# A change to a kernel

A Trainium2 kernel in raw Bass. Each change is traced through the code before it is run; then its result is given, and at the end why.

## The inputs

From the reference program:

~~~python
D_MODEL = 1024
BATCH = 1
SEQ = 256
DEPTH = 2
CHUNK = 64
QBLK = 128
EPS = 1e-6
A_HEADS = 8
A_HEAD_DIM = 64
A_WIDTH = A_HEADS * A_HEAD_DIM
A_DECAY_LORA = 64
A_AAA_LORA = 64
A_GATE_LORA = 128
A_GN_EPS = 64e-5
A_DECAY_SCALE = 0.6065306597126334
A_SHIFT_COLS = 3 * A_WIDTH + A_DECAY_LORA + A_AAA_LORA + A_GATE_LORA
A_SPLIT_POINTS = (A_WIDTH, 2 * A_WIDTH, 3 * A_WIDTH, 3 * A_WIDTH + A_DECAY_LORA,
                  3 * A_WIDTH + A_DECAY_LORA + A_AAA_LORA)
B_HEADS = 8
B_HEAD_DIM = 64
B_WIDTH = B_HEADS * B_HEAD_DIM
C_HEADS = 4
C_QK_DIM = 64
C_V_DIM = 2 * C_QK_DIM
C_QK_COLS = C_HEADS * 2 * C_QK_DIM
C_WIDTH = C_HEADS * C_V_DIM
ROPE_THETA = 500000.0
C_ROT_DIMS = C_QK_DIM // 4
N_BRANCHES = 3
D_FF = 2816
CONV_WIDTH = 3
GROUP_POINTS = (A_SHIFT_COLS,
                A_SHIFT_COLS + 3 * B_WIDTH,
                A_SHIFT_COLS + 3 * B_WIDTH + 2 * C_QK_COLS + C_WIDTH)
IN_COLS = GROUP_POINTS[2] + N_BRANCHES * D_MODEL
def setup_inputs(seed: int = 0) -> dict:
    key = jax.random.key(seed)
    ks = iter(jax.random.split(key, 40))
    nrm = lambda shape, scale: scale * jax.random.normal(next(ks), shape, jnp.float32)
    L, D = DEPTH, D_MODEL
    return {
        'x': nrm((BATCH, SEQ, D), 1.0),
        'norm_mix_g': 1.0 + nrm((L, D), 0.02),
        'norm_ffn_g': 1.0 + nrm((L, D), 0.02),
        'w_in': nrm((L, D, IN_COLS), D ** -0.5),
        'rwkv_mu': jax.random.uniform(next(ks), (L, A_SHIFT_COLS), jnp.float32),
        'rwkv_w0': nrm((L, A_WIDTH), 0.5),
        'rwkv_w_up': nrm((L, A_DECAY_LORA, A_WIDTH), 0.5 * A_DECAY_LORA ** -0.5),
        'rwkv_a0': nrm((L, A_WIDTH), 0.5),
        'rwkv_a_up': nrm((L, A_AAA_LORA, A_WIDTH), 0.5 * A_AAA_LORA ** -0.5),
        'rwkv_g_up': nrm((L, A_GATE_LORA, A_WIDTH), A_GATE_LORA ** -0.5),
        'rwkv_k_k': 0.85 + nrm((L, A_WIDTH), 0.05),
        'rwkv_k_a': 1.0 + nrm((L, A_WIDTH), 0.05),
        'rwkv_r_k': nrm((L, A_HEADS, A_HEAD_DIM), 0.1),
        'rwkv_ln_w': 1.0 + nrm((L, A_WIDTH), 0.02),
        'rwkv_ln_b': nrm((L, A_WIDTH), 0.02),
        'diff_lambda': nrm((L, 4, C_QK_DIM), 0.1),
        'diff_subln_g': 1.0 + nrm((L, C_V_DIM), 0.02),
        'w_branch_a': nrm((L, A_WIDTH, D), A_WIDTH ** -0.5),
        'w_branch_b': nrm((L, B_WIDTH, D), B_WIDTH ** -0.5),
        'w_branch_c': nrm((L, C_WIDTH, D), C_WIDTH ** -0.5),
        'w_out': nrm((L, D, D), D ** -0.5),
        'ffn_w_up': nrm((L, D, 2 * D_FF), D ** -0.5),
        'ffn_conv_w': nrm((L, CONV_WIDTH, 2 * D_FF), CONV_WIDTH ** -0.5),
        'ffn_conv_b': nrm((L, 2 * D_FF), 0.02),
        'ffn_w_down': nrm((L, D_FF, D), D_FF ** -0.5),
        'norm_final_g': 1.0 + nrm((D,), 0.02),
    }
def setup_inputs(seed=0):
    import zlib
    import numpy as np
    out = dict(_drawn_inputs(seed))
    spreads = {}
    factors = {'norm_ffn_g': 2.879,
     'rwkv_k_k': 8.0,
     'rwkv_ln_w': 7.148,
     'rwkv_ln_b': 6.401,
     'diff_lambda': 5.249,
     'diff_subln_g': 4.801,
     'ffn_conv_b': 2.954,
     'norm_final_g': 2.794}
    for name, (base, spread) in spreads.items():
        noise = np.random.default_rng([zlib.crc32(name.encode()), seed]).standard_normal(out[name].shape)
        drawn = base * np.exp(spread * noise) if base else spread * noise
        out[name] = __import__('jax').numpy.asarray(drawn.astype(out[name].dtype))
    for name, factor in factors.items():
        out[name] = (out[name] * factor).astype(out[name].dtype)
    return out
~~~

## The kernel

This version passes the check below. Parts that the changes do not touch are left out, as marked.

~~~python
from contextlib import ExitStack
import concourse.bass as bass
from concourse import mybir
F32 = mybir.dt.float32
F32R = mybir.dt.float32r
F16 = mybir.dt.float16
ALU = mybir.AluOpType
ACT = mybir.ActivationFunctionType
AX = mybir.AxisListType
P = 128
T = 256
D = 1024
KT = D // P
C = 128
HD = 64
AH = 8
CH = 4
BW = 512
BT = BW // P
FT = 2816 // P
SLAB = 1024
RING = 4
AHEAD = 3
DECAY_SCALE = 0.6065306597126334
A_SLABS = 14
DENSE = ([("A", j) for j in range(A_SLABS)]
# ... lines 27 to 33 left out
SLABS = FFN0 + 3 * FT
FU = 4
FTURNS = (FT - 2) // FU
OUTS, OUT_OF = [], {}
# ... lines 38 to 47 left out
BANK = [0, 1, 2, 5] + [(m - 4) % 3 for m in range(4, len(OUTS) - KT)] + [5, 6, 7, 3] * 2
BEFORE = {m: max(p for p in range(m) if BANK[p] == BANK[m]) for m in range(len(OUTS)) if BANK[m] in BANK[:m]}
EMPTIED = {m: OUTS[:m + 1].count(OUTS[m]) for m in range(len(OUTS))}
WORK = [
# ... lines 52 to 57 left out
    ("u1", 1), ("o", 0), ("o", 1), ("mat", 2, "ab"), ("mat", 2, "akb"), ("mat", 3, "ab"), ("mat", 3, "akb"), ("m1",
    2, 16), ("m1", 3, 16), ("dxy", 2, 16), ("dxy", 3, 16), ("m1", 2, 32), ("m1", 3, 32), ("dxy", 2, 32), ("dxy", 3,
    32), ("m1", 2, 64), ("m1", 3, 64), ("dxy", 2, 64), ("dxy", 3, 64), ("rhs0", 2), ("rhs0", 3), ("u0", 2), ("u0",
    3), ("s1", 2), ("s1", 3), ("rhs1", 2), ("rhs1", 3), ("u1", 2), ("u1", 3), ("o", 2), ("o", 3), ("gn1",), ("bz",
    0), ("gn2",), ("btri", 0), ("bz", 1), ("gn3",), ("rope", 0), ("bav", 0), ("btri", 1), ("bz", 2), ("rope", 1),
    ("gn4",), ("bav", 1), ("bz", 3), ("btri", 2), ("bav", 2), ("btri", 3), ("bav", 3), ("cs", 0, 0), ("gsig", 0),
    ("cs", 0, 1), ("gsig", 1), ("ct", 0), ("cs", 1, 0), ("cs", 1, 1), ("cav", 0), ("ct", 1), ("cs", 2, 0), ("cs", 2,
    1), ("cav", 1), ("ct", 2), ("cs", 3, 0), ("cs", 3, 1), ("cav", 2), ("ct", 3), ("cav", 3), ("crms",), ("gsig",
    2), ("gsig", 3), ("xs", 1)]
def placed(text):
    out, rest = [], list(WORK)
    for word in text.split():
        kind, _, span = word[0], word[0], word[1:]
        if kind == "+":
            for _ in range(int(span or 1)):
                out.append(rest.pop(0))
        else:
            first, _, last = span.partition("-")
            out += [(kind, n) for n in range(int(first), int(last or first) + 1)]
    return out + rest
STEPS = placed(
# ... lines 79 to 82 left out
ACT_STEPS = placed(
# ... lines 84 to 89 left out
DVE_STEPS = placed(
# ... lines 91 to 97 left out
TIMES = {}
ORD = {}
for _s in STEPS:
    ORD[_s] = TIMES.get(_s[0], 0)
    TIMES[_s[0]] = ORD[_s] + 1
X_STEP = {s: i for i, s in enumerate(s for s in STEPS if s[0] == "dxy" and s[2] < 64)}
X_STEPS = len(X_STEP)
CF = {"ident": (0, 128), "ones": (128, 128), "bones": (256, 128), "pad0": (384, 128), "triN": (512, 128),
      "onesN": (640, 128), "cos": (768, 256), "sin": (1024, 256), "rowL": (1280, 128), "rowR": (1408, 64),
      "eps": (1472, 1), "gneps": (1473, 1), "kkb": (1474, 1), "one": (1475, 1), "zero": (1476, 1), "quart": (1477, 4)}
NCF = 1482
BASE = 16
LEVELS = (16, 32, 64)
CB = {"maskS": (0, 128), "maskI": (128, 128)}
CB.update({f"level{z}": (256 + 64 * i, 64) for i, z in enumerate(LEVELS[:-1])})
NCB = 256 + 64 * (len(LEVELS) - 1)
PM, _o = {}, 0
for _name, _w in (("g", 8), ("mu", 14), ("w0", 4), ("a0", 4), ("k_k", 4), ("k_a", 4), ("r_k", 4), ("ln_w", 4),
                  ("ln_b", 4), ("subln", 1), ("lam", 4), ("li", 1), ("omli", 1), ("wa_up", 512), ("g_up", 512)):
    PM[_name] = (_o, _w)
    _o += _w
NPM = _o + _o % 2
UPS = PM["wa_up"][0]
X_PART = [slice(0, 2), slice(2, 4), slice(4, 8)]
HALF = [slice(0, SLAB // 2), slice(SLAB // 2, SLAB)]
NPF = 8 + 8 * FT
ACT_OWN = {"turn": 0, "layer": 20}
DVE_OWN = {"turn": 8, "layer": 124}
class Own:
    def __init__(self, eng, sem, counts):
        self.eng, self.sem, self.counts = eng, sem, counts
        self.base, self.n = 0, 0
    def mark(self, ins):
        ins.then_inc(self.sem, 1)
        self.n += 1
        return self.n
    def wait(self, n=None):
        self.eng.wait_ge(self.sem, self.base + (self.n if n is None else n))
def hybrid_blocks(nc, x_t, w_in, mix_in, ffn_in, fin_in, cf_in, cb_in, y_out):
    DEPTH = w_in.shape[0] // SLABS
    with ExitStack() as ctx:
        def sb(name, shape, dt=F32):
            return ctx.enter_context(nc.sbuf_tensor("sb_" + name, shape, dt))
        def sem(name):
            return ctx.enter_context(nc.semaphore(name))
# ... lines 143 to 151 left out
        inv = sb("inv", [P, 6400])
        yf = sb("yf", [P, 2, 4, C])
        qb = sb("qb", [P, BT, T])
        kb = sb("kb", [P, BT, T])
# ... lines 156 to 159 left out
        cf = sb("cf", [P, NCF])
        cb = sb("cb", [P, NCB], F16)
# ... lines 162 to 168 left out
        def cst(name):
            a, n = CF[name]
            return cf[:, a:a + n]
        def unit(i, n=1):
            return rw[:, i * 1024:(i + n) * 1024]
        def tiles(i, n=1):
            return unit(i, n).rearrange("p (c t) -> p c t", t=T)
        R, K, V, KKt, A_, SG = [tiles(i) for i in (0, 1, 2, 4, 5, 6)]
        AR = unit(8, 2).rearrange("p (c h a t) -> p c h a t", c=BT, h=2, a=2)
        SQ, SB = tiles(8), tiles(9)
        PP = rw[:, 10240:10240 + 8 * (C + 1)].rearrange("p (n t) -> p n t", t=C + 1)
        DD, DG = rw[:, 10240:10496], rw[:, 10496:10752]
        Vn = unit(10).rearrange("p (h c) -> p h c", h=2)
        BKn = unit(7).rearrange("p (a c) -> p a c", a=2)
        RHS = rw[:, 6144:6144 + 256].rearrange("p (c n) -> p c n", c=2)
        NU = rw[:, 6400:6400 + 512].rearrange("p (c h n) -> p c h n", c=2, h=2)
        OT = KKt
        GATE_UNIT = (1, 2, 5, 0, 3, 4)
        HF = unit(0, 2).rearrange("p (c t) -> p c t", t=T)
        XSQ = unit(2, 2).rearrange("p (c t) -> p c t", t=T)
        MG = unit(6, 2).rearrange("p (c t) -> p c t", t=T)
        BTMP = unit(8, 2).rearrange("p (b s c t) -> p b s c t", b=2, s=2, t=T)
        TMP = qb[:, 0:2, :]
        UM = unit(8).rearrange("p (s t) -> p s t", s=4)
        CV = unit(9).rearrange("p (s t) -> p s t", s=4)
        ABT = inv[:, 0:2048].rearrange("p (c i n) -> p c i n", c=2, i=4)
        KBT = inv[:, 2048:4096].rearrange("p (c i n) -> p c i n", c=2, i=4)
        X = inv[:, 4096:4608].rearrange("p (c i n) -> p c i n", c=2, i=4)
        Y = inv[:, 4608:5120].rearrange("p (c i n) -> p c i n", c=2, i=4)
        M1 = inv[:, 5120:5632].rearrange("p (c i n) -> p c i n", c=2, i=4)
        BLK = [slice(HD * b, HD * (b + 1)) for b in range(2)]
        OTHER = BLK[::-1]
        QUART = cst("quart")
        BIN = qc[:, 0, :]
        BTMP16 = qc[:, 1, 0:128]
        BA, BX = [kc[:, a:a + 2, :].rearrange("p c t -> p (c t)") for a in (0, 2)]
        BXT = BA
        BOUT = [vc[:, a, :].rearrange("p (n d k) -> p n d k", d=2, k=16) for a in range(2)]
        W1 = AB = [inv[:, a:a + 768].rearrange("p (h n) -> p h n", h=2) for a in (0, 1536)]
        SP = [inv[:, a:a + 768].rearrange("p (h n) -> p h n", h=2) for a in (768, 2304)]
        PARTNER = [tiles(8), tiles(9)]
        PC = inv[:, 2304:3328].rearrange("p (s m n) -> p s m n", s=2, m=2)
        ATC = inv[:, 3328:4352].rearrange("p (s k t) -> p s k t", s=2, k=2)
        OC = inv[:, 4352:5376].rearrange("p (c t) -> p c t", c=CH)
        OSQ = inv[:, 5376:6400].rearrange("p (c t) -> p c t", c=CH)
        psum = ctx.enter_context(nc.psum_tensor("psum", [P, 8, 512], F32))
        bank = [psum[:, i, :] for i in range(8)]
        def banks(b, n=2):
            return psum[:, b:b + n, :]
        def mask(name):
            a, n = CB[name]
            return cb[:, a:a + n]
        def par(name, i=0, n=1):
            a = PM[name][0]
            return pm[:, a + i:a + i + n]
# ... lines 224 to 252 left out
        pe_ = {k: sem("pe_" + k) for k in TIMES
               if k not in ("D", "E", "xs", "gsig", "prepa", "prepb", "rk", "kkn", "kkq", "lora", "gn3", "gn4", "rope",
                            "sel", "sol", "back", "place")}
        act_ = {k: sem("act_" + k) for k in TIMES
                if k not in ("D", "E", "xs", "norm", "prepa", "prepb", "bon", "mat", "m1", "dxy", "rhs0", "s1", "rhs1",
                             "rope", "gsig", "blk", "sol", "place")}
        dve_ = {k: sem("dve_" + k) for k in TIMES
                if k not in ("D", "E", "xs", "norm", "lora", "up", "kkq", "natv", "natk", "u0", "u1", "o", "gsig",
                             "ct", "cav", "blk", "back")}
# ... lines 262 to 268 left out
        def n_of(kind, l, k):
            return l * TIMES[kind] + k
        def n_out(l, m):
            return emptied[OUTS[m]], l * OUTS.count(OUTS[m]) + EMPTIED[m]
        OUT_BV, OUT_CV = OUT_OF[DENSE.index(("Bv", 3))][1], OUT_OF[DENSE.index(("Cv", 3))][1]
        OUT_BK, OUT_CQ, OUT_CK, OUT_O = (OUT_OF[DENSE.index(k)][0] for k in (("Bk", 3), ("Cq", 3), ("Ck", 3), ("O", 0)))
        def ahead_in(split, l, i, n):
            split(None, (n + AHEAD) % RING, l * SLABS + 3 * FU * i + n,
                  l * (16 * SLABS // RING) + (16 * 3 * FU // RING) * i + 16 * ((n + AHEAD) // RING + 1))
        def tap(col, k):
            return pf[:, bass.ds(col + k, 1)]
        def gate(g, c, n=1):
            i = GATE_UNIT[2 * g + c // BT]
            return tiles(i)[:, c % BT:c % BT + n, :]
        def on_diagonal(v):
            src = banks(4).rearrange("p h (k n) -> p (h k) n", n=HD)[:, :, BASE * v:BASE * (v + 1)]
            return BIN.rearrange("p (q k) -> p k q", k=16), src
        def a_tile(j):
            if j < 2:
                return (DD, DG)[j][:, :]
            return (K, R, V)[(j - 2) // BT][:, (j - 2) % BT, :]
        @block.sync
        def _(sp):
            def load_x(b):
                k = X_PART[b]
                sp.dma_start(x[:, k, :], x_t[:, k, :]).then_inc(x_in[b], 16)
# ... lines 295 to 341 left out
        def _(pe):
            def mm(out, lhsT, rhs, start, stop):
                return pe.matmul(out, lhsT, rhs, start=start, stop=stop, skip_group_check=True)
            def after(sig, kind, l, k):
                if k:
                    pe.wait_ge(sig[kind], n_of(kind, l, k))
            def split_mm(out, w, a, start, stop):
                mm(out, w[0], a[0], start, False)
                mm(out, w[0], a[1], False, False)
                return mm(out, w[1], a[0], False, stop)
# ... lines 352 to 384 left out
            def two_slabs(slab, s0_, tiles):
                pe.wait_ge(lo_done, slab + 2)
                for k in range(KT):
                    pe.wait_ge(split_l, tiles + k + 1)
                    for i in range(2):
                        s, cols = (s0_ + i) % RING, slice(k * P, (k + 1) * P)
                        last = split_mm(bank[i][:, 0:T], (hi[:, s, cols], lo[:, s, cols]),
                                        (hh[:, k, :], hl[:, k, :]), k == 0, k == KT - 1)
                        if k == KT - 1:
                            last.then_inc(slab_done, 1)
# ... lines 395 to 411 left out
            def first_slab():
                pe.wait_ge(first_lo, 1)
                for k in range(KT):
                    if k == KT // 2:
                        pe.wait_ge(lo_done, 1)
                    pe.wait_ge(split_l, k + 1)
                    cols = slice(k * P, (k + 1) * P)
                    last = split_mm(bank[0][:, 0:T], (hi[:, 0, cols], lo[:, 0, cols]), (hh[:, k, :], hl[:, k, :]),
                                    k == 0, k == KT - 1)
                last.then_inc(slab_done, 1)
            def norm(n):
                pe.wait_ge(squared, n + 1)
                for c in range(2):
                    mm(bank[4][:, 0:T], cst("ones"), XSQ[:, c, :], c == 0, False)
                for c in range(2):
                    for tok in range(2):
                        last = mm(bank[4][:, T + tok:T + tok + 1], XSQ[:, c, tok * P:(tok + 1) * P],
                                  cst("ones")[:, 0:1], False, c == 1)
                last.then_inc(pe_["norm"], 1)
            def step(l, s):
# ... lines 432 to 596 left out
                elif kind in ("gn1", "gn2"):
                    if kind == "gn1":
                        pe.wait_ge(act_["o"], n_of("o", l, BT))
                        pe.wait_ge(act_["u1"], n_of("u1", l, BT))
                    else:
                        pe.wait_ge(act_["gn1"], n_of("gn1", l, 1))
                    for b in range(2):
                        last = mm(bank[5 + b][:, :], cst("bones"),
                                  unit(4 if kind == "gn1" else 7)[:, b * 512:(b + 1) * 512], True, True)
                    last.then_inc(pe_[kind], 1)
                elif kind == "bz":
                    if c == 0:
                        pe.wait_ge(*n_out(l, OUT_BK))
                        pe.wait_ge(*n_out(l, OUT_BV))
                        pe.wait_ge(act_["o"], n_of("o", l, BT))
                    elif c == 1:
                        pe.wait_ge(act_["gn2"], n_of("gn2", l, 1))
                    else:
                        pe.wait_ge(act_["btri"], n_of("btri", l, c - 1))
                    for k in range(2):
                        for hp in range(2):
                            rows = slice(HD * hp, HD * (hp + 1))
                            last = mm(bank[3 + 2 * j + hp][:, k * T:T + k * P], kb[rows, c, k * P:(k + 1) * P],
                                      qb[rows, c, k * P:T], k == 0, False)
                    last.then_inc(pe_["bz"], 1)
                elif kind == "btri":
                    pe.wait_ge(dve_["bz"], n_of("bz", l, c + 1))
                    for hp in range(2):
                        out = bank[3 + 2 * j + hp]
                        mm(out[:, 0:T + P], cst("triN"), SP[j][:, hp, :], False, False)
                        last = mm(out[:, P:T], cst("onesN"), SP[j][:, hp, T:T + P], False, True)
                    last.then_inc(pe_["btri"], 1)
                elif kind == "bav":
                    pe.wait_ge(dve_["btri"], n_of("btri", l, c + 1))
                    if c:
                        pe.wait_ge(dve_["bav"], l * BT + c)
                    for k in range(2):
                        for hp in range(2):
                            rows, h = slice(HD * hp, HD * (hp + 1)), 2 * c + hp
                            last = mm(bank[7][rows, k * P:T], vb[:, k, h * HD:(h + 1) * HD],
                                      AB[j][:, hp, k * T:T + k * P], k == 0, k == 1)
                    last.then_inc(pe_["bav"], 1)
                elif kind == "cs":
                    h, tt, n, keys = s[1], s[2], ORD[s], P * (s[2] + 1)
                    if n == 0:
                        pe.wait_ge(*n_out(l, OUT_CV))
                        pe.wait_ge(dve_["rope"], n_of("rope", l, 2))
                        pe.wait_ge(act_["btri"], n_of("btri", l, BT))
                    if n >= 2:
                        pe.wait_ge(act_["cs"], n_of("cs", l, n - 1))
                    for m in range(2):
                        rows, out = slice(HD * m, HD * (m + 1)), bank[3 + 2 * (n % 2) + m]
                        mm(out[:, 0:keys], qc[rows, h, tt * P:(tt + 1) * P], kc[rows, h, 0:keys], True, False)
                    for m in range(2):
                        rows, out = slice(HD * m, HD * (m + 1)), bank[3 + 2 * (n % 2) + m]
                        last = mm(out[:, keys - 64:keys], cst("rowL")[rows, :], cst("rowR")[rows, :], False, True)
                    last.then_inc(pe_["cs"], 1)
                elif kind == "ct":
                    h = c
                    pe.wait_ge(dve_["cs"], n_of("cs", l, 2 * h + 2))
                    if h == 0:
                        pe.wait_ge(dve_["bav"], l * BT + BT)
                    after(act_, "cav", l, h)
                    for n, (tt, b) in enumerate(((0, 0), (1, 0), (1, 1))):
                        last = pe.transpose(bank[7][:, n * P:(n + 1) * P], PC[:, tt, 0, b * P:(b + 1) * P],
                                            cst("ident"))
                    last.then_inc(pe_["ct"], 1)
                elif kind == "cav":
                    h = c
# ... lines 666 to 676 left out
            def ffn_up(l, t, u, slab, s0_, first):
                for which in range(2):
                    s = (s0_ + which) % RING
                    pe.wait_ge(lo_done, slab + (which + 1))
                    if not first:
                        pe.wait_ge(up_scaled, l * 2 * FT + 2 * t + (which - 3))
                    for k in range(KT):
                        cols = slice(k * P, (k + 1) * P)
                        last = split_mm(bank[2 * (u % 2) + which][:, 0:T], (hi[:, s, cols], lo[:, s, cols]),
                                        (hh[:, k, :], hl[:, k, :]), k == 0, k == KT - 1)
                    last.then_inc(slab_done, 1)
            def ffn_down(l, t, u, slab, s, first, last=False):
                pe.wait_ge(lo_done, slab + 1)
                pe.wait_ge(prod_l, l * FT + t + 1)
                for c in range(KT):
                    cols = slice(c * P, (c + 1) * P)
                    out = split_mm(bank[4 + c // 2][:, (c % 2) * T:(c % 2 + 1) * T], (hi[:, s, cols], lo[:, s, cols]),
                                   (oh[:, u % 2, :], ol[:, u % 2, :]), first and c % 2 == 0, False)
                    if c == KT - 1:
                        out.then_inc(slab_done, 1)
                    elif last and c % 2:
                        out.then_inc(down_done, 1)
# ... lines 699 to 724 left out
        def _(act):
            own = Own(act, act_own_s, ACT_OWN)
            def load_parameters(l):
                act.dma_start(pm[:, 0:UPS], mix_in[l, :, 0:UPS]).then_inc(mix_in_s, 16)
                if l:
                    act.dma_start(pm[:, UPS:], mix_in[l, :, UPS:]).then_inc(ups_in_s, 16)
            def do(out, in_, func, scale=1.0, bias=0.0, **kw):
                return act.activation(out, in_, func, scale=scale, bias=bias, **kw)
            def split(m, s, used, landed):
                act.wait_ge(raw_in[s], landed)
                if used is not None:
                    act.wait_ge(slab_done, used)
                do(hi[:, s, :], raw[:, s, :], ACT.Copy).then_inc(hi_done, 1)
            def ahead(l, n):
                split(n + AHEAD, (n + AHEAD) % RING, l * SLABS + n if n else None,
                      l * (16 * SLABS // RING) + 16 * ((n + AHEAD) // RING + 1))
            def hi_merged(l, cp):
                pair = slice(2 * cp, 2 * cp + 2)
                act.wait_ge(merged, l * (KT // 2) + cp + 1)
                do(oh[:, pair, :], MG[:, pair, :], ACT.Copy).then_inc(merged_h, 1)
# ... lines 745 to 772 left out
            def square(b):
                do(XSQ[:, 2 * b:2 * b + 2, :], x[:, 2 * b:2 * b + 2, :], ACT.Square).then_inc(square_done, 1)
            def norm(n, b=4, w=T + 2):
                act.wait_ge(pe_["norm"], n + 1)
                own.mark(do(rs[:, 0:w], bank[b][:, 0:w], ACT.Ln, scale=1.0 / D, bias=cst("eps")))
                own.wait()
                do(rs[:, 0:w], rs[:, 0:w], ACT.Exp, scale=-0.5).then_inc(rms_inv, 1)
            def step(l, s):
# ... lines 781 to 892 left out
                elif kind == "gn1":
                    act.wait_ge(dve_["gn1"], n_of("gn1", l, 1))
                    do(unit(7), unit(4), ACT.Square).then_inc(act_["gn1"], 1)
                elif kind == "gn2":
                    act.wait_ge(pe_["gn2"], n_of("gn2", l, 1))
                    for b in range(2):
                        own.mark(do(unit(6)[:, b * 512:(b + 1) * 512], bank[5 + b][:, :], ACT.Ln, scale=1.0 / HD,
                                    bias=cst("gneps")))
                    own.wait()
                    do(unit(6), unit(6), ACT.Exp, scale=-0.5).then_inc(act_["gn2"], 1)
                elif kind == "gn3":
                    act.wait_ge(dve_["gn2"], n_of("gn2", l, 1))
                    for c in range(BT):
                        ins = do(OT[:, c, :], OT[:, c, :], ACT.Identity, scale=par("ln_w", c), bias=par("ln_b", c))
                    ins.then_inc(act_["gn3"], 1)
                elif kind == "gn4":
                    act.wait_ge(dve_["gn3"], n_of("gn3", l, 1))
                    do(oh[:, 0:BT, :], OT, ACT.Copy).then_inc(act_["gn4"], 1)
                elif kind == "bz":
                    act.wait_ge(pe_["bz"], n_of("bz", l, c + 1))
                    own.mark(do(W1[j][:, :, :], banks(3 + 2 * j)[:, :, 0:T + P], ACT.Abs))
                    own.wait()
                    own.mark(do(W1[j][:, :, :], W1[j][:, :, :], ACT.Exp, scale=-1.0))
                    own.wait()
                    do(W1[j][:, :, :], W1[j][:, :, :], ACT.Ln, bias=cst("one")).then_inc(act_["bz"], 1)
                elif kind == "btri":
                    act.wait_ge(pe_["btri"], n_of("btri", l, c + 1))
                    do(AB[j][:, :, :], banks(3 + 2 * j)[:, :, 0:T + P], ACT.Exp).then_inc(act_["btri"], 1)
                elif kind == "bav":
                    act.wait_ge(pe_["bav"], n_of("bav", l, c + 1))
                    do(oh[:, BT + c, :], bank[7][:, 0:T], ACT.Copy).then_inc(act_["bav"], 1)
                elif kind == "cs":
                    n, keys = ORD[s], P * (s[2] + 1)
                    f = 28 + 12 * (n % 2)
                    act.wait_ge(dve_mid["cs"], n_of("cs", l, n + 1))
                    for m in range(2):
                        ins = do(PC[:, n % 2, m, 0:keys], bank[3 + 2 * (n % 2) + m][:, 0:keys], ACT.Exp,
                                 scale=HD ** -0.5, bias=small[:, f + 2 + m:f + 3 + m],
                                 accum_out=small[:, f + 4 + m:f + 5 + m])
                    ins.then_inc(act_["cs"], 1)
                elif kind == "ct":
                    act.wait_ge(pe_["ct"], n_of("ct", l, c + 1))
                    do(ATC[:, c % 2, 0, :], bank[7][:, 0:T], ACT.Copy)
                    do(ATC[:, c % 2, 1, P:T], bank[7][:, T:T + P], ACT.Copy).then_inc(act_["ct"], 1)
                elif kind == "cav":
                    act.wait_ge(pe_["cav"], n_of("cav", l, c + 1))
                    do(OC[:, c, :], bank[7][:, 0:T], ACT.Copy)
                    do(OSQ[:, c, :], bank[7][:, 0:T], ACT.Square).then_inc(act_["cav"], 1)
                elif kind == "crms":
                    act.wait_ge(pe_["crms"], n_of("crms", l, 1))
                    for b in range(2):
                        own.mark(do(OSQ[:, 2 * b:2 * b + 2, :].rearrange("p c t -> p (c t)"), bank[3 + b][:, :], ACT.Ln,
                                    scale=1.0 / (2 * HD), bias=cst("eps")))
                    own.wait()
                    do(OSQ[:, :, :], OSQ[:, :, :], ACT.Exp, scale=-0.5).then_inc(act_mid["crms"], 1)
                    act.wait_ge(dve_mid["crms"], n_of("crms", l, 1))
                    do(oh[:, 2 * BT:3 * BT, :], OC[:, :, :], ACT.Copy).then_inc(act_["crms"], 1)
                elif kind == "gsig":
                    act.wait_ge(*n_out(l, OUT_OF[DENSE.index(("G", KT * min(c, 2) + KT - 1))][0]))
                    for i in ((1, 2), (5, 0), (3,), (4,))[c]:
                        ins = do(unit(i), unit(i), ACT.Sigmoid)
                    ins.then_inc(gates_ready, 1)
                    if c == 1:
                        act.wait_ge(dve_["gn4"], n_of("gn4", l, 1))
                        act.wait_ge(dve_mid["lam"], n_of("lam", l, 1))
                        load_parameters(l + 1)
                    if c in (1, 3):
                        act.preload_act_table_set("natural_log_exp_and_others")
            def conv(l, t, u, which, col, reuse):
                act.wait_ge(up_scaled, l * 2 * FT + 2 * t + (which + 1))
                if reuse:
                    act.wait_ge(prod_l, l * FT + t + (-1))
                k = 2 * (u % 2) + which
                do(CV[:, k, :], UM[:, k, :], ACT.Identity, scale=tap(col, 2), bias=tap(col, 3)).then_inc(tap2, 1)
            def silu(l, t, u):
                act.wait_ge(conv_done, l * 2 * FT + 2 * t + 1)
                g = CV[:, 2 * (u % 2), :]
                do(g, g, ACT.Silu).then_inc(silu_done, 1)
            def product(l, t, u):
                act.wait_ge(prod_done, l * FT + t + 1)
                do(oh[:, u % 2, :], CV[:, 2 * (u % 2), :], ACT.Copy).then_inc(prod_h, 1)
            def first_hi_of(half):
                act.wait_ge(raw_in[0] if half else first_in, 16)
                do(hi[:, 0, HALF[half]], raw[:, 0, HALF[half]], ACT.Copy).then_inc(hi_done if half else first_hi, 1)
                if half == 0:
                    act.wait_ge(mix_in_s, 16)
# ... lines 979 to 1018 left out
            def scale_by_g(c):
                do(HF[:, c, :], x[:, c, :], ACT.Copy, scale=fin[:, c:c + 1]).then_inc(scaled, 1)
# ... lines 1021 to 1026 left out
        def _(dve):
# ... lines 1028 to 1030 left out
            def bc(ap, n, w):
                return ap.unsqueeze(2).broadcast_to([P, n, w])
            def rep(ap, n):
                return ap.unsqueeze(1).broadcast_to([P, n, ap.shape[1]])
            def rep_on(ap, n):
                return ap.unsqueeze(1).broadcast_to([ap.shape[0], n, ap.shape[1]])
            def quads(ap):
                return ap.rearrange("p (i n) -> p i n", i=4)
            def split(m, s, used, landed):
                if used is not None:
                    dve.wait_ge(slab_done, used)
                dve.wait_ge(hi_done, m + 1)
                tt(lo[:, s, :], raw[:, s, :], hi[:, s, :].bitcast(F32), ALU.subtract).then_inc(lo_done, 1)
            def ahead(l, n):
                split(l * SLABS + (n + AHEAD), (n + AHEAD) % RING, l * SLABS + n if n else None, None)
            def lo_x(l, half, t):
                dve.wait_ge(split_h, l * 2 * KT + KT * half + t + 1)
                stt(hl[:, t, :], x[:, t, :], pf[:, t:t + 1] if half else par("g", t),
                    hh[:, t, :].bitcast(F32), ALU.mult, ALU.subtract).then_inc(split_l, 1)
            def add_squares(n):
                dve.wait_ge(square_done, 4 * n + 4)
                own.mark(tt(XSQ[:, 0:4, :], XSQ[:, 0:4, :], XSQ[:, 4:8, :], ALU.add))
                own.wait()
                tt(XSQ[:, 0:2, :], XSQ[:, 0:2, :], XSQ[:, 2:4, :], ALU.add).then_inc(squared, 1)
            def lo_merged(l, cp):
                pair = slice(2 * cp, 2 * cp + 2)
                dve.wait_ge(merged_h, l * (KT // 2) + cp + 1)
                tt(ol[:, pair, :], MG[:, pair, :], oh[:, pair, :].bitcast(F32), ALU.subtract).then_inc(merged_l, 1)
            def mix_before(l, j):
                dst = a_tile(j)
                dve.wait_ge(mixed_now, l * A_SLABS + j + 1)
                stt(dst[:, 1:T], TMP[:, j % 2, 0:T - 1], par("mu", j), dst[:, 1:T], ALU.mult, ALU.add)\
                    .then_inc(mixed, 1)
            def rotate(l, i):
                q = (qc, kc)[i]
                dve.wait_ge(partner_in[i], 64 * l + 64)
                own.mark(tt(PARTNER[i], PARTNER[i], rep(cst("sin"), BT), ALU.mult))
                own.mark(tt(q[:, :, :], q[:, :, :], rep(cst("cos"), BT), ALU.mult))
                own.wait()
                tt(q[:, :, :], q[:, :, :], PARTNER[i], ALU.add).then_inc(dve_["rope"], 1)
# ... lines 1071 to 1124 left out
            def step(l, s):
# ... lines 1126 to 1302 left out
                elif kind == "gn1":
                    dve.wait_ge(pe_["gn1"], n_of("gn1", l, 1))
                    for b in range(2):
                        cols = slice(b * 512, (b + 1) * 512)
                        ins = stt(unit(4)[:, cols], bank[5 + b][:, :], -1.0 / HD, unit(4)[:, cols], ALU.mult, ALU.add)
                    ins.then_inc(dve_["gn1"], 1)
                elif kind == "gn2":
                    dve.wait_ge(act_["gn2"], n_of("gn2", l, 1))
                    tt(unit(4), unit(4), unit(6), ALU.mult).then_inc(dve_["gn2"], 1)
                elif kind == "gn3":
                    dve.wait_ge(act_["gn3"], n_of("gn3", l, 1))
                    own.mark(tt(unit(4), unit(4), unit(0), ALU.add))
                    own.wait()
                    tt(unit(4), unit(4), unit(3), ALU.mult).then_inc(dve_["gn3"], 1)
                elif kind == "gn4":
                    dve.wait_ge(act_["gn4"], n_of("gn4", l, 1))
                    tt(ol[:, 0:BT, :], OT, oh[:, 0:BT, :].bitcast(F32), ALU.subtract).then_inc(dve_["gn4"], 1)
                elif kind == "bz":
                    dve.wait_ge(act_["bz"], n_of("bz", l, c + 1))
                    own.mark(stt(SP[j][:, :, :], banks(3 + 2 * j)[:, :, 0:T + P], 0.0, W1[j][:, :, :], ALU.max, ALU.add))
                    own.wait()
                    for hp in range(2):
                        diag = SP[j][:, hp, :].rearrange("p (k n) -> p k n", n=P)[:, 0:3:2, :]
                        ins = tt(diag, diag, rep(mask("maskS"), 2), ALU.mult)
                    ins.then_inc(dve_["bz"], 1)
                elif kind == "btri":
                    dve.wait_ge(act_["btri"], n_of("btri", l, c + 1))
                    for hp in range(2):
                        diag = AB[j][:, hp, :].rearrange("p (k n) -> p k n", n=P)[:, 0:3:2, :]
                        ins = stt(diag, diag, 3e38, rep(mask("maskS"), 2), ALU.min, ALU.mult)
                    ins.then_inc(dve_["btri"], 1)
                elif kind == "bav":
                    dve.wait_ge(act_["bav"], l * BT + c + 1)
                    tt(ol[:, BT + c, :], bank[7][:, 0:T], oh[:, BT + c, :].bitcast(F32), ALU.subtract)\
                        .then_inc(dve_["bav"], 1)
                elif kind == "cs":
                    n, keys = ORD[s], P * (s[2] + 1)
                    f = 28 + 12 * (n % 2)
                    dve.wait_ge(pe_["cs"], n_of("cs", l, n + 1))
                    own.mark(dve.tensor_reduce(small[:, f:f + 2],
                                               banks(3 + 2 * (n % 2))[:, :, 0:keys],
                                               AX.X, ALU.max))
                    own.wait()
                    dve.tensor_scalar(small[:, f + 2:f + 4], small[:, f:f + 2], -HD ** -0.5, None, ALU.mult)\
                        .then_inc(dve_mid["cs"], 1)
                    dve.wait_ge(act_["cs"], n_of("cs", l, n + 1))
                    own.mark(dve.reciprocal(small[:, f + 6:f + 8], small[:, f + 4:f + 6]))
                    own.wait()
                    dve.wait_ge(dve_["lam"], n_of("lam", l, 1))
                    own.mark(tt(small[:, f + 8:f + 9], small[:, f + 7:f + 8], small[:, 4:5], ALU.mult))
# ... lines 1353 to 1366 left out
            def scale_up(l, t, u, which, slab):
                k = 2 * (u % 2) + which
                dve.wait_ge(slab_done, slab + 1)
                tt(UM[:, k, :], bank[k][:, 0:T], rs[:, 0:T], ALU.mult).then_inc(up_scaled, 1)
            def conv(l, t, u, which, col):
                k = 2 * (u % 2) + which
                dve.wait_ge(tap2, l * 2 * FT + 2 * t + (which + 1))
                own.mark(stt(CV[:, k, 1:T], UM[:, k, 0:T - 1], tap(col, 1), CV[:, k, 1:T], ALU.mult, ALU.add))
                own.wait()
                stt(CV[:, k, 2:T], UM[:, k, 0:T - 2], tap(col, 0), CV[:, k, 2:T], ALU.mult, ALU.add)\
                    .then_inc(conv_done, 1)
            def product(l, t, u):
                g, v = CV[:, 2 * (u % 2), :], CV[:, 2 * (u % 2) + 1, :]
                dve.wait_ge(silu_done, l * FT + t + 1)
                dve.wait_ge(conv_done, l * 2 * FT + 2 * t + 2)
                tt(g, g, v, ALU.mult).then_inc(prod_done, 1)
            def product_lo(l, t, u):
                dve.wait_ge(prod_h, l * FT + t + 1)
                tt(ol[:, u % 2, :], CV[:, 2 * (u % 2), :], oh[:, u % 2, :].bitcast(F32), ALU.subtract)\
                    .then_inc(prod_l, 1)
            def first_lo_of(half):
                cols = HALF[half]
                dve.wait_ge(hi_done if half else first_hi, 1)
                tt(lo[:, 0, cols], raw[:, 0, cols], hi[:, 0, cols].bitcast(F32), ALU.subtract)\
                    .then_inc(lo_done if half else first_lo, 1)
            def add_down(l, b):
                if b < 3:
                    dve.wait_ge(down_done, 3 * l + b + 1)
                else:
                    dve.wait_ge(slab_done, l * SLABS + SLABS)
                pair = x[:, 2 * b:2 * b + 2, :].rearrange("p c t -> p (c t)")
                tt(pair, pair, bank[4 + b][:, :], ALU.add).then_inc(x_ready, 1)
# ... lines 1399 to 1442 left out
            for b in range(4):
                pair = HF[:, 2 * b:2 * b + 2, :]
                dve.wait_ge(scaled, 2 * b + 2)
                tt(pair, pair, rep(rs[:, 0:T], 2), ALU.mult).then_inc(y_ready, 1)
        return nc
def constants():
    import numpy as np
    cf, cb = np.zeros((P, NCF), np.float32), np.zeros((P, NCB), np.float32)
    def put(dst, where, name, a):
        dst[:a.shape[0], where[name][0]:where[name][0] + where[name][1]] = a
    i = np.arange(P)
    row, col = i[:, None], i[None, :]
    put(cf, CF, "ident", np.eye(P))
    put(cf, CF, "ones", np.ones((P, P)))
    put(cf, CF, "bones", row // HD == col // HD)
    half = HD // 8
    put(cf, CF, "triN", -(row >= col).astype(np.float32))
    put(cf, CF, "onesN", -np.ones((P, P)))
    inv_freq = np.float32(500000.0) ** (-np.arange(0, 2 * half, 2, dtype=np.float32) / np.float32(2 * half))
    ang = inv_freq[:, None].astype(np.float32) * np.arange(T, dtype=np.float32)[None, :]
    cos, sin = np.ones((P, T)), np.zeros((P, T))
# ... lines 1464 to 1468 left out
    put(cf, CF, "sin", sin)
    put(cf, CF, "rowL", np.broadcast_to((i < 64).astype(np.float32)[None, :], (P, P)))
    put(cf, CF, "rowR", np.full((P, 64), -1e30 / HD))
    for name, v in (("eps", 1e-6), ("gneps", 64e-5), ("kkb", 10 * np.log(2.0)), ("one", 1.0)):
        put(cf, CF, name, np.full((P, 1), v))
    put(cf, CF, "quart", row // BASE % 4 == np.arange(4)[None, :])
    put(cb, CB, "maskS", row < col)
    put(cb, CB, "maskI", row <= col)
    def level(t, s, z):
        return (t // (2 * z) == s // (2 * z)) & (t // z % 2 == 1) & (s // z % 2 == 0)
    row, col = row % HD, col[:, 0:HD]
    eye = (row == col).astype(np.float32)
# ... lines 1481 to 1483 left out
def lay_out(a):
    import numpy as np
    L = a["w_in"].shape[0]
    f = {k: np.asarray(v) for k, v in a.items()}
    def cols_major(w, cols):
        n, k, m = w.shape
        return w.reshape(n, k // P, P, m // cols, cols).transpose(0, 3, 2, 1, 4)
# ... lines 1491 to 1493 left out
    def square(x):
        return cols_major(x, P).reshape(L, -1, P, SLAB)
    def values(x):
        return x.reshape(L, 4, 2, P, BW).transpose(0, 1, 3, 2, 4).reshape(L, 4, P, SLAB)
# ... lines 1498 to 1511 left out
    parts.append(np.stack(ffn, axis=1))
    stream = np.concatenate(parts, axis=1).reshape(L * SLABS, P, SLAB)
    stream = np.concatenate([stream, np.zeros((RING, P, SLAB), np.float32)])
    def vec(x):
        return x.reshape(L, -1, P).transpose(0, 2, 1)
# ... lines 1517 to 1531 left out
    cf, cb = constants()
# ... lines 1533 to 1536 left out
_INS = ["x_t", "w_stream", "mix_par", "ffn_par", "final_g", "const_f", "const_b"]
def kernel(**inputs):
# ... lines 1539 to 1543 left out
    args = [nc.dram_tensor(n, arrays[n].shape, mybir.dt.from_np(arrays[n].dtype), kind="ExternalInput").ap()
            for n in _INS]
    y = nc.dram_tensor("y_t", (P, KT, T), F32, kind="ExternalOutput").ap()
# ... lines 1547 to 1551 left out
~~~

## The check

Each version is built for the chip and then run in the instruction-level simulator with its race detector on. The run must end, and the outputs must be finite and agree with the reference within bounds. A version can fail by a data race, a semaphore race, a deadlock, NaN or inf, wrong values, a read of memory that it has not written, or a refusal by the build. The simulator fills memory that was never written with NaN and refuses most reads of bytes that still belong to an earlier tile. The race detector takes semaphore waits and drains, with what follows from them, as order. Queue order serves between TensorE's matmuls and transposes, except in the row-tile case below; on another engine it does not order a compute instruction's write after an earlier compute instruction's read, whatever the distance. It also counts as data races, when nothing orders them, two engines on one PSUM bank and 32-partition quadrant, reads included; two matmuls from different row tiles of one tiling mode into one bank and quadrant; and two Pool instructions in which different Q7 cores both read or both write the same 16 partitions, the cores being counted from each operand's start partition. A wait on an engine's compute instruction covers its earlier compute instructions. Most reads of SBUF or PSUM bytes last written under another tensor's name are refused, padding included.

## Change 1, to the kernel above

~~~diff
--- before.py
+++ after.py
@@ -58,12 +58,12 @@
     ("u1", 1), ("o", 0), ("o", 1), ("mat", 2, "ab"), ("mat", 2, "akb"), ("mat", 3, "ab"), ("mat", 3, "akb"), ("m1",
     2, 16), ("m1", 3, 16), ("dxy", 2, 16), ("dxy", 3, 16), ("m1", 2, 32), ("m1", 3, 32), ("dxy", 2, 32), ("dxy", 3,
     32), ("m1", 2, 64), ("m1", 3, 64), ("dxy", 2, 64), ("dxy", 3, 64), ("rhs0", 2), ("rhs0", 3), ("u0", 2), ("u0",
-    3), ("s1", 2), ("s1", 3), ("rhs1", 2), ("rhs1", 3), ("u1", 2), ("u1", 3), ("o", 2), ("o", 3), ("gn1",), ("bz",
-    0), ("gn2",), ("btri", 0), ("bz", 1), ("gn3",), ("rope", 0), ("bav", 0), ("btri", 1), ("bz", 2), ("rope", 1),
-    ("gn4",), ("bav", 1), ("bz", 3), ("btri", 2), ("bav", 2), ("btri", 3), ("bav", 3), ("cs", 0, 0), ("gsig", 0),
-    ("cs", 0, 1), ("gsig", 1), ("ct", 0), ("cs", 1, 0), ("cs", 1, 1), ("cav", 0), ("ct", 1), ("cs", 2, 0), ("cs", 2,
-    1), ("cav", 1), ("ct", 2), ("cs", 3, 0), ("cs", 3, 1), ("cav", 2), ("ct", 3), ("cav", 3), ("crms",), ("gsig",
-    2), ("gsig", 3), ("xs", 1)]
+    3), ("s1", 2), ("s1", 3), ("rhs1", 2), ("rhs1", 3), ("u1", 2), ("u1", 3), ("o", 2), ("o", 3), ("gn1",),
+    ("gn2",), ("bz", 0), ("gn3",), ("bz", 1), ("btri", 0), ("rope", 0), ("bav", 0), ("bz", 2), ("btri", 1),
+    ("gn4",), ("bav", 1), ("bz", 3), ("btri", 2), ("rope", 1), ("bav", 2), ("btri", 3), ("gsig", 0), ("bav", 3),
+    ("cs", 0, 0), ("cs", 0, 1), ("gsig", 1), ("ct", 0), ("cs", 1, 0), ("cs", 1, 1), ("cav", 0), ("ct", 1), ("cs", 2,
+    0), ("cs", 2, 1), ("cav", 1), ("ct", 2), ("cs", 3, 0), ("cs", 3, 1), ("cav", 2), ("ct", 3), ("cav", 3),
+    ("crms",), ("gsig", 2), ("gsig", 3), ("xs", 1)]
 def placed(text):
     out, rest = [], list(WORK)
     for word in text.split():
@@ -102,15 +102,15 @@
     TIMES[_s[0]] = ORD[_s] + 1
 X_STEP = {s: i for i, s in enumerate(s for s in STEPS if s[0] == "dxy" and s[2] < 64)}
 X_STEPS = len(X_STEP)
-CF = {"ident": (0, 128), "ones": (128, 128), "bones": (256, 128), "pad0": (384, 128), "triN": (512, 128),
-      "onesN": (640, 128), "cos": (768, 256), "sin": (1024, 256), "rowL": (1280, 128), "rowR": (1408, 64),
-      "eps": (1472, 1), "gneps": (1473, 1), "kkb": (1474, 1), "one": (1475, 1), "zero": (1476, 1), "quart": (1477, 4)}
-NCF = 1482
+CF = {"ident": (0, 128), "ones": (128, 128), "bones": (256, 128), "pad0": (384, 128), "cos": (512, 256), "sin": (768, 256),
+      "rowL": (1024, 128), "rowR": (1152, 64), "eps": (1216, 1), "gneps": (1217, 1), "kkb": (1218, 1),
+      "zero": (1219, 1), "quart": (1220, 4)}
+NCF = 1224
 BASE = 16
 LEVELS = (16, 32, 64)
-CB = {"maskS": (0, 128), "maskI": (128, 128)}
-CB.update({f"level{z}": (256 + 64 * i, 64) for i, z in enumerate(LEVELS[:-1])})
-NCB = 256 + 64 * (len(LEVELS) - 1)
+CB = {"maskS": (0, 128), "maskI": (128, 128), "skip": (256, 384)}
+CB.update({f"level{z}": (640 + 64 * i, 64) for i, z in enumerate(LEVELS[:-1])})
+NCB = 640 + 64 * (len(LEVELS) - 1)
 PM, _o = {}, 0
 for _name, _w in (("g", 8), ("mu", 14), ("w0", 4), ("a0", 4), ("k_k", 4), ("k_a", 4), ("r_k", 4), ("ln_w", 4),
                   ("ln_b", 4), ("subln", 1), ("lam", 4), ("li", 1), ("omli", 1), ("wa_up", 512), ("g_up", 512)):
@@ -121,7 +121,7 @@
 X_PART = [slice(0, 2), slice(2, 4), slice(4, 8)]
 HALF = [slice(0, SLAB // 2), slice(SLAB // 2, SLAB)]
 NPF = 8 + 8 * FT
-ACT_OWN = {"turn": 0, "layer": 20}
+ACT_OWN = {"turn": 0, "layer": 12}
 DVE_OWN = {"turn": 8, "layer": 124}
 class Own:
     def __init__(self, eng, sem, counts):
@@ -204,8 +204,9 @@
         BA, BX = [kc[:, a:a + 2, :].rearrange("p c t -> p (c t)") for a in (0, 2)]
         BXT = BA
         BOUT = [vc[:, a, :].rearrange("p (n d k) -> p n d k", d=2, k=16) for a in range(2)]
-        W1 = AB = [inv[:, a:a + 768].rearrange("p (h n) -> p h n", h=2) for a in (0, 1536)]
-        SP = [inv[:, a:a + 768].rearrange("p (h n) -> p h n", h=2) for a in (768, 2304)]
+        STAY = AB = [inv[:, a:a + 768].rearrange("p (h n) -> p h n", h=2) for a in (0, 4352)]
+        LEFT = [inv[:, a:a + 768] for a in (768, 5120)]
+        TAKE = [inv[:, 1536:2304], unit(10)[:, 0:768]]
         PARTNER = [tiles(8), tiles(9)]
         PC = inv[:, 2304:3328].rearrange("p (s m n) -> p s m n", s=2, m=2)
         ATC = inv[:, 3328:4352].rearrange("p (s k t) -> p s k t", s=2, k=2)
@@ -609,25 +610,27 @@
                         pe.wait_ge(*n_out(l, OUT_BK))
                         pe.wait_ge(*n_out(l, OUT_BV))
                         pe.wait_ge(act_["o"], n_of("o", l, BT))
-                    elif c == 1:
                         pe.wait_ge(act_["gn2"], n_of("gn2", l, 1))
-                    else:
+                    elif c > 1:
                         pe.wait_ge(act_["btri"], n_of("btri", l, c - 1))
+                        pe.wait_ge(dve_["btri"], n_of("btri", l, c - 1))
                     for k in range(2):
                         for hp in range(2):
                             rows = slice(HD * hp, HD * (hp + 1))
-                            last = mm(bank[3 + 2 * j + hp][:, k * T:T + k * P], kb[rows, c, k * P:(k + 1) * P],
-                                      qb[rows, c, k * P:T], k == 0, False)
+                            last = mm(bank[3 + 2 * j + hp][:, k * P:k * T + P], qb[rows, c, k * P:(k + 1) * P],
+                                      kb[rows, c, 0:(k + 1) * P], k == 0, k == 1)
                     last.then_inc(pe_["bz"], 1)
                 elif kind == "btri":
                     pe.wait_ge(dve_["bz"], n_of("bz", l, c + 1))
-                    for hp in range(2):
-                        out = bank[3 + 2 * j + hp]
-                        mm(out[:, 0:T + P], cst("triN"), SP[j][:, hp, :], False, False)
-                        last = mm(out[:, P:T], cst("onesN"), SP[j][:, hp, T:T + P], False, True)
+                    for n, (b, col) in enumerate(((0, 0), (1, 0), (0, P))):
+                        for hp in range(2):
+                            cols = slice(col + (2 - b) * P * hp, col + (2 - b) * P * hp + P)
+                            last = pe.transpose(bank[3 + 2 * j + b][:, cols],
+                                                TAKE[j][:, hp * 384 + n * P:hp * 384 + (n + 1) * P], cst("ident"))
                     last.then_inc(pe_["btri"], 1)
                 elif kind == "bav":
                     pe.wait_ge(dve_["btri"], n_of("btri", l, c + 1))
+                    pe.wait_ge(act_["btri"], n_of("btri", l, c + 1))
                     if c:
                         pe.wait_ge(dve_["bav"], l * BT + c)
                     for k in range(2):
@@ -642,6 +645,7 @@
                         pe.wait_ge(*n_out(l, OUT_CV))
                         pe.wait_ge(dve_["rope"], n_of("rope", l, 2))
                         pe.wait_ge(act_["btri"], n_of("btri", l, BT))
+                        pe.wait_ge(dve_["btri"], n_of("btri", l, BT))
                     if n >= 2:
                         pe.wait_ge(act_["cs"], n_of("cs", l, n - 1))
                     for m in range(2):
@@ -910,14 +914,12 @@
                     do(oh[:, 0:BT, :], OT, ACT.Copy).then_inc(act_["gn4"], 1)
                 elif kind == "bz":
                     act.wait_ge(pe_["bz"], n_of("bz", l, c + 1))
-                    own.mark(do(W1[j][:, :, :], banks(3 + 2 * j)[:, :, 0:T + P], ACT.Abs))
-                    own.wait()
-                    own.mark(do(W1[j][:, :, :], W1[j][:, :, :], ACT.Exp, scale=-1.0))
-                    own.wait()
-                    do(W1[j][:, :, :], W1[j][:, :, :], ACT.Ln, bias=cst("one")).then_inc(act_["bz"], 1)
+                    z = banks(3 + 2 * j)[:, :, 0:T + P]
+                    do(STAY[j], z, ACT.Sigmoid, scale=-1.0)
+                    do(TAKE[j].rearrange("p (h n) -> p h n", h=2), z, ACT.Sigmoid).then_inc(act_["bz"], 1)
                 elif kind == "btri":
                     act.wait_ge(pe_["btri"], n_of("btri", l, c + 1))
-                    do(AB[j][:, :, :], banks(3 + 2 * j)[:, :, 0:T + P], ACT.Exp).then_inc(act_["btri"], 1)
+                    do(AB[j][:, :, P:T], bank[4 + 2 * j][:, 0:T].rearrange("p (h n) -> p h n", h=2), ACT.Copy).then_inc(act_["btri"], 1)
                 elif kind == "bav":
                     act.wait_ge(pe_["bav"], n_of("bav", l, c + 1))
                     do(oh[:, BT + c, :], bank[7][:, 0:T], ACT.Copy).then_inc(act_["bav"], 1)
@@ -956,7 +958,7 @@
                         act.wait_ge(dve_["gn4"], n_of("gn4", l, 1))
                         act.wait_ge(dve_mid["lam"], n_of("lam", l, 1))
                         load_parameters(l + 1)
-                    if c in (1, 3):
+                    if c != 2:
                         act.preload_act_table_set("natural_log_exp_and_others")
             def conv(l, t, u, which, col, reuse):
                 act.wait_ge(up_scaled, l * 2 * FT + 2 * t + (which + 1))
@@ -1319,18 +1321,17 @@
                     tt(ol[:, 0:BT, :], OT, oh[:, 0:BT, :].bitcast(F32), ALU.subtract).then_inc(dve_["gn4"], 1)
                 elif kind == "bz":
                     dve.wait_ge(act_["bz"], n_of("bz", l, c + 1))
-                    own.mark(stt(SP[j][:, :, :], banks(3 + 2 * j)[:, :, 0:T + P], 0.0, W1[j][:, :, :], ALU.max, ALU.add))
+                    for hp in range(2):
+                        ins = dve.tensor_tensor_scan(LEFT[j][:, hp * 384:(hp + 1) * 384][:, ::-1],
+                                                     STAY[j][:, hp, ::-1], mask("skip")[:, ::-1], 1.0, ALU.mult, ALU.max)
+                    own.mark(ins)
                     own.wait()
-                    for hp in range(2):
-                        diag = SP[j][:, hp, :].rearrange("p (k n) -> p k n", n=P)[:, 0:3:2, :]
-                        ins = tt(diag, diag, rep(mask("maskS"), 2), ALU.mult)
-                    ins.then_inc(dve_["bz"], 1)
+                    tt(TAKE[j][:, 0:767], TAKE[j][:, 0:767], LEFT[j][:, 1:768], ALU.mult).then_inc(dve_["bz"], 1)
                 elif kind == "btri":
-                    dve.wait_ge(act_["btri"], n_of("btri", l, c + 1))
-                    for hp in range(2):
-                        diag = AB[j][:, hp, :].rearrange("p (k n) -> p k n", n=P)[:, 0:3:2, :]
-                        ins = stt(diag, diag, 3e38, rep(mask("maskS"), 2), ALU.min, ALU.mult)
-                    ins.then_inc(dve_["btri"], 1)
+                    dve.wait_ge(pe_["btri"], n_of("btri", l, c + 1))
+                    tt(AB[j].rearrange("p h (k n) -> p h k n", n=P)[:, :, 0:3:2, :],
+                       bank[3 + 2 * j][:, :].rearrange("p (h k n) -> p h k n", h=2, k=2), mask("maskS").unsqueeze(1).broadcast_to([P, 2, P]).unsqueeze(1)
+                       .broadcast_to([P, 2, 2, P]), ALU.mult).then_inc(dve_["btri"], 1)
                 elif kind == "bav":
                     dve.wait_ge(act_["bav"], l * BT + c + 1)
                     tt(ol[:, BT + c, :], bank[7][:, 0:T], oh[:, BT + c, :].bitcast(F32), ALU.subtract)\
@@ -1456,8 +1457,6 @@
     put(cf, CF, "ones", np.ones((P, P)))
     put(cf, CF, "bones", row // HD == col // HD)
     half = HD // 8
-    put(cf, CF, "triN", -(row >= col).astype(np.float32))
-    put(cf, CF, "onesN", -np.ones((P, P)))
     inv_freq = np.float32(500000.0) ** (-np.arange(0, 2 * half, 2, dtype=np.float32) / np.float32(2 * half))
     ang = inv_freq[:, None].astype(np.float32) * np.arange(T, dtype=np.float32)[None, :]
     cos, sin = np.ones((P, T)), np.zeros((P, T))
@@ -1469,11 +1468,12 @@
     put(cf, CF, "sin", sin)
     put(cf, CF, "rowL", np.broadcast_to((i < 64).astype(np.float32)[None, :], (P, P)))
     put(cf, CF, "rowR", np.full((P, 64), -1e30 / HD))
-    for name, v in (("eps", 1e-6), ("gneps", 64e-5), ("kkb", 10 * np.log(2.0)), ("one", 1.0)):
+    for name, v in (("eps", 1e-6), ("gneps", 64e-5), ("kkb", 10 * np.log(2.0))):
         put(cf, CF, name, np.full((P, 1), v))
     put(cf, CF, "quart", row // BASE % 4 == np.arange(4)[None, :])
     put(cb, CB, "maskS", row < col)
     put(cb, CB, "maskI", row <= col)
+    put(cb, CB, "skip", np.concatenate([row <= col, np.zeros((P, P)), row <= col], axis=1))
     def level(t, s, z):
         return (t // (2 * z) == s // (2 * z)) & (t // z % 2 == 1) & (s // z % 2 == 0)
     row, col = row % HD, col[:, 0:HD]
~~~

### Trace

1. The hunks, in the diff's order.
- `WORK`: `gn2` moves before `bz 0`, `btri 0` after `bz 1`, `rope 1` later, and `gsig 0` before `bav 3`.
- `CF`/`CB`: `triN`, `onesN` and `one` go, offsets shift, and fp16 `skip` (384 columns) arrives.
- `ACT_OWN["layer"]`: 20 to 12.
- Views: `STAY = AB` at inv 0 and 4352, `LEFT` at 768 and 5120, `TAKE` at inv 1536 and unit 10.
- PE `bz`: operands swapped, waits altered. PE `btri`: six transposes. `bav` and `cs` each gain a wait.
- ACT `bz`: two Sigmoids; `btri`: a Copy. `gsig` preloads a table after 0 too.
- DVE `bz`: two scans and a product; `btri`: a masked copy out of PSUM.
- `constants()`: follows the tables.

2. Schedule list. The replaced span holds the same 22 steps up to `gsig 1`, so `"+N"` counts still add up. Does a cycle appear? PE runs gn1, gn2, bz 0, bz 1, btri 0. `bz 0` waits for `act_["gn2"]`, and ACT and DVE both run gn2 before bz 0. DVE gn3 needs ACT gn3, which needs DVE gn2, earlier. These close.

3. `gsig 0` on ACT now waits for an emptied G tile before `bav 3`. PE `bav 3` needs `dve_["bav"]` of `bav 2` and both btri's, none behind gsig 0. By the waits of the `WORK` steps alone, PE can run up to `ct 0`. DVE, however, stops at its `bav 3` for ACT. Whether DVE must empty a G tile after that depends on the placement strings, which are left out. It stays open as a risk, not a finding.

4. Constants. `quart` ends at 1220+4 = 1224 = `NCF`. `skip` ends at 640, where the levels begin, and `NCB` = 768. Printed uses of `triN`, `onesN` and `cst("one")` all go. Uses in omitted lines cannot be seen. `skip` is built before `row, col` are redefined, so its pieces are 128 by 128.

5. Own counts. ACT loses two marks on each of four `bz` steps: 20-8 = 12. DVE `bz` keeps one mark per step and `btri` none, so 124 stands.

6. PE `bz`. The output slice `k * P:k * T + P` is 0:128 for k=0 and 128:384 for k=1; rhs widths are 128 and 256. Only k=0 starts. It clears the bank's bits, so k=1 overwrites fresh columns, as the Trainium skill's PSUM page states. The two row tiles hp=0,1 go to separate banks 3+2j+hp. The result has queries on partitions and keys on columns.

7. Bank reuse. For c=1 the wait vanished; banks 5 and 6 were read by ACT gn2. Is `bz 1` ordered after it? PE passed `act_["gn2"]` in `bz 0` earlier on its queue, so yes; DVE gn1's reads precede ACT gn1. For c=2, `act_["btri"]` and `dve_["btri"]` both reach n=1, which means both readers of banks 3 and 4 are done. c=3 likewise for 5 and 6. `cs` waits for all four on both engines.

8. The mathematics. The old weight was exp(z_s - sum over i>=s of softplus), with masked keys out. That is sigmoid(z_s) times the product of sigmoid(-z_i) for s<i<query. The reversed scan computes state = max(stay*state, skip). At column 383 downward, keys at or past the query give 1, then the product accumulates. Columns 255..128 have skip 0 and continue it. At column 127, `row <= col` holds for every row, so the state resets for query block 0. Thus LEFT[n] is inclusive, and `TAKE[0:767] * LEFT[1:768]` excludes the own key.

9. Edges of that product: columns 127, 383 and 767 take a neighbour's value or none. Each is the last key of a diagonal block, where `maskS` (`row < col`) zeroes every query. All operands are finite sigmoids. LEFT is fully written by both scans before the product, and `own.wait()` on the second covers the first.

10. Transposes. n=0 goes to bank 3+2j at 0 and 256, n=1 to bank 4+2j at 0 and 128, n=2 to bank 3+2j at 128 and 384. ACT copies bank 4+2j into `AB[:, :, P:T]`; DVE takes bank 3+2j as (h, k, n) into blocks 0 and 2. That equals the layout `bav` reads: 0:256 for key block 0, 256:384 for block 1. ACT and DVE read different banks, so no collision. PE waits for `dve_["bz"]`, behind ACT's z reads.

11. Legality. The masked copy has one PSUM input, fp32 output and three free dimensions; the scan has two SBUF inputs starting at partition 0, so no quadrant mismatch. Step -1 with fp16 is element aligned. Whether the builder takes `::-1` is not decided by the printed lines, and the Trainium skill does not say.

12. Buffer reuse. ACT writes STAY/TAKE[0] at c=2 after `pe_["bz"]` 3; PE runs btri 0 and bav 0 before bz 2, and PE matmuls complete in order. For c=3, btri 1 and bav 1 precede bz 3. LEFT[j] rewritten by the scan follows its earlier DVE read through dve bz, pe btri, dve btri, pe bz, act bz. AB over STAY: both writers wait for `pe_["btri"]`, itself behind the scan.

13. New overlaps. STAY[1] and LEFT[1] cover X, Y and M1, whose printed consumers precede `o`, awaited at `bz 0`. OC and OSQ cover 4352:6400; ACT writes them after `pe_["cav"]`, after bav 3. TAKE[1] ends at rw 11008, below PP's end 11272, in the same tensor. Vn's PE use ends with `o`; the gates use units 0 to 5, PARTNER 8 and 9. ACT writes every TAKE byte before a read.

14. Weighing: no printed line fails. Remaining risks are the unseen placement around `gsig 0`, unseen constant uses, and reversed slices. The riskiest new access is ACT's write of STAY[1] over X and Y, closed by `pe.wait_ge(act_["o"], n_of("o", l, BT))` on the way to `pe_["bz"]`. The forecast is a pass.

Verdict before the run: it passes the check (chance of passing: 79 in 100).

### Result

The version passed the check.

## Why change 1 passed

A near version failed with a data race:

~~~text
PsumBankConflict: PSUM bank conflict (core 0): DVE READ(psum) and the earlier Activation READ(psum) both use PSUM bank 3, partitions 0-31, and nothing orders them: the earlier instruction is Activation instruction #156 and engine DVE is only synchronized with Activation instructions through #155.
Prior Instruction I-6994 : ACT Activation wait:S[pe_btri]>=1 out=[dt.float32@sb_inv_set+128:[[6400, 128], [384, 2], [1, 128]]] in=[dt.float32@psum_set+1664:[[4096, 128], [512, 2], [1, 128]], 0, 1, 0] func=ActivationFunctionType.Copy  update:S[act_btri]++1
[cut]
~~~

From that version to this one:

~~~diff
--- before.py
+++ after.py
@@ -623,8 +623,8 @@
                 elif kind == "btri":
                     pe.wait_ge(dve_["bz"], n_of("bz", l, c + 1))
-                    for n in range(3):
+                    for n, (b, col) in enumerate(((0, 0), (1, 0), (0, P))):
                         for hp in range(2):
-                            cols = slice(n * P, (n + 1) * P)
-                            last = pe.transpose(bank[3 + 2 * j + hp][:, cols],
+                            cols = slice(col + (2 - b) * P * hp, col + (2 - b) * P * hp + P)
+                            last = pe.transpose(bank[3 + 2 * j + b][:, cols],
                                                 TAKE[j][:, hp * 384 + n * P:hp * 384 + (n + 1) * P], cst("ident"))
                     last.then_inc(pe_["btri"], 1)
@@ -920,5 +920,5 @@
                 elif kind == "btri":
                     act.wait_ge(pe_["btri"], n_of("btri", l, c + 1))
-                    do(AB[j][:, :, P:T], banks(3 + 2 * j)[:, :, P:T], ACT.Copy).then_inc(act_["btri"], 1)
+                    do(AB[j][:, :, P:T], bank[4 + 2 * j][:, 0:T].rearrange("p (h n) -> p h n", h=2), ACT.Copy).then_inc(act_["btri"], 1)
                 elif kind == "bav":
                     act.wait_ge(pe_["bav"], n_of("bav", l, c + 1))
@@ -1330,7 +1330,6 @@
                 elif kind == "btri":
                     dve.wait_ge(pe_["btri"], n_of("btri", l, c + 1))
-                    to, of = [t.rearrange("p h (k n) -> p h k n", n=P)[:, :, 0:3:2, :]
-                              for t in (AB[j], banks(3 + 2 * j)[:, :, 0:T + P])]
-                    tt(to, of, mask("maskS").unsqueeze(1).broadcast_to([P, 2, P]).unsqueeze(1)
+                    tt(AB[j].rearrange("p h (k n) -> p h k n", n=P)[:, :, 0:3:2, :],
+                       bank[3 + 2 * j][:, :].rearrange("p (h k n) -> p h k n", h=2, k=2), mask("maskS").unsqueeze(1).broadcast_to([P, 2, P]).unsqueeze(1)
                        .broadcast_to([P, 2, 2, P]), ALU.mult).then_inc(dve_["btri"], 1)
                 elif kind == "bav":
~~~

The riskiest place is `btri`. After `pe_["btri"]`, ACT and DVE both drain the transposes out of PSUM, and nothing orders one against the other. The passing version splits the data by bank: `bank[3 + 2 * j + b]` puts the n=1 transposes in bank 4+2j and n=0 and n=2 in bank 3+2j. ACT then reads only `bank[4 + 2 * j][:, 0:T]` and DVE only `bank[3 + 2 * j][:, :]`.

The near version chose the bank by `hp`, and both engines read `banks(3 + 2 * j)`. Its message names ACT instruction I-6994 reading `psum_set+1664`, which is 3*512+128: bank 3, column 128. DVE was synchronized only through Activation #155, and the read is #156. The DVE instruction is not named; it is likely the `maskS` product of `btri`.

The deciding rule is in the message and in the Trainium skill's PSUM page: two engines on one bank and 32-partition quadrant collide, reads and disjoint columns included. On a chip the near version risks `PSUM_COLLISION` (not run).

Reuse of the banks is closed by the paired `act_["btri"]` and `dve_["btri"]` waits in PE `bz` for c > 1 and in `cs`.

The trace in hindsight. The forecast was right. Step 10 decided it: "ACT and DVE read different banks, so no collision", and its columns recount correctly. Step 9 is incomplete: "columns 127, 383 and 767" leaves out 511 (384+127), the last diagonal key of block 0 for hp=1, which takes LEFT 512; `maskS` zeroes it too. Step 13 rests partly on left-out lines: the code of the X, Y, M1 and Vn consumers is not printed, and PP's use is not closed by its end at 11272. Its "cover X" is also loose: STAY[1] starts at 4352, so only the second half of X (4096:4608) is overlapped, which does no harm. Steps 3 and 4 left placement and unseen constant uses open, and step 11 the `::-1` slices; the simulator and build pass settles these for this version.

To carry over. When a change hands one PSUM result to ScalarE and VectorE under the same TensorE wait, list the bank and quadrant each engine reads; disjoint columns or read-only access do not separate them.
